# A change to a kernel

A Trainium2 kernel in Tile for eight cores. Each change is traced through the code before it is run; then its result is given, and at the end why.

## The inputs

From the reference program:

~~~python
D_MODEL = 2048
BATCH = 1
SEQ = 256
DEPTH = 1
DEC_BATCH = 1
DEC_SEQ = 256
PAST_LEN = 128
GRID_W = 64
NA_HEADS = 8
NA_HEAD_DIM = 128
NA_WIN_H = 8
NA_WIN_W = 16
MLA_HEADS = 8
Q_LORA = 512
KV_LORA = 512
NOPE_DIM = 128
ROPE_DIM = 64
V_DIM = 128
ROPE_BASE = 10000.0
Q_BLOCK = 128
N_EXPERTS = 16
EC_CAPACITY = 2
EXPERT_FF = 1024
EPS = 1e-6
NA_WIDTH = NA_HEADS * NA_HEAD_DIM
MLA_WIDTH = MLA_HEADS * V_DIM
MIX_WIDTH = NA_WIDTH + MLA_WIDTH
QK_DIM = NOPE_DIM + ROPE_DIM
P_TOTAL = 3 * NA_WIDTH + Q_LORA + KV_LORA + ROPE_DIM
SPLITS = (NA_WIDTH, 2 * NA_WIDTH, 3 * NA_WIDTH, 3 * NA_WIDTH + Q_LORA, 3 * NA_WIDTH + Q_LORA + KV_LORA)
kernel_name = 'hymba_na_mla_expert_choice_encoder'
_drawn_inputs = setup_float32
def setup_float32(seed: int = 0) -> dict:
    key = jax.random.key(0)
    ks = jax.random.split(key, 24)
    f32 = jnp.float32
    L = DEPTH
    def nrm(k, shape, fan_in):
        return jax.random.normal(k, shape, f32) * (fan_in ** -0.5)
    def gain(k, shape):
        return 1.0 + 0.05 * jax.random.normal(k, shape, f32)
    return {
        'x_prompt': jax.random.normal(ks[0], (BATCH, SEQ, D_MODEL), f32),
        'x_sample': jax.random.normal(ks[1], (DEC_BATCH, DEC_SEQ, D_MODEL), f32),
        'norm1_g': gain(ks[2], (L, D_MODEL)),
        'w_in': nrm(ks[3], (L, D_MODEL, P_TOTAL), D_MODEL),
        'na_q_norm': gain(ks[4], (L, NA_HEAD_DIM)),
        'na_k_norm': gain(ks[5], (L, NA_HEAD_DIM)),
        'na_rpb': 0.02 * jax.random.normal(ks[6], (L, NA_HEADS, 2 * NA_WIN_H - 1, 2 * NA_WIN_W - 1), f32),
        'q_a_norm': gain(ks[7], (L, Q_LORA)),
        'w_q_up': nrm(ks[8], (L, Q_LORA, MLA_HEADS * QK_DIM), Q_LORA),
        'kv_a_norm': gain(ks[9], (L, KV_LORA)),
        'w_kv_up': nrm(ks[10], (L, KV_LORA, MLA_HEADS * (NOPE_DIM + V_DIM)), KV_LORA),
        'mla_qn_norm': gain(ks[11], (L, NOPE_DIM)),
        'mla_qr_norm': gain(ks[12], (L, ROPE_DIM)),
        'mla_kn_norm': gain(ks[13], (L, NOPE_DIM)),
        'mla_kr_norm': gain(ks[14], (L, ROPE_DIM)),
        'na_out_norm': gain(ks[15], (L, NA_WIDTH)),
        'mla_out_norm': gain(ks[16], (L, MLA_WIDTH)),
        'w_out': nrm(ks[17], (L, MIX_WIDTH, D_MODEL), MIX_WIDTH),
        'norm2_g': gain(ks[18], (L, D_MODEL)),
        'w_router': nrm(ks[19], (L, D_MODEL, N_EXPERTS), D_MODEL),
        'w_gate': nrm(ks[20], (L, N_EXPERTS, D_MODEL, EXPERT_FF), D_MODEL),
        'w_up': nrm(ks[21], (L, N_EXPERTS, D_MODEL, EXPERT_FF), D_MODEL),
        'w_down': nrm(ks[22], (L, N_EXPERTS, EXPERT_FF, D_MODEL), EXPERT_FF),
    }
def setup_float32(seed=0):
    import zlib
    import numpy as np
    out = dict(_drawn_inputs(seed))
    spreads = {}
    factors = {'na_rpb': 3.702,
     'mla_qr_norm': 3.684,
     'mla_kr_norm': 3.103,
     'mla_qn_norm': 4.958,
     'mla_kn_norm': 4.629,
     'norm2_g': 2.785}
    for name, (base, spread) in spreads.items():
        noise = np.random.default_rng([zlib.crc32(name.encode()), seed]).standard_normal(out[name].shape)
        drawn = base * np.exp(spread * noise) if base else spread * noise
        out[name] = __import__('jax').numpy.asarray(drawn.astype(out[name].dtype))
    for name, factor in factors.items():
        out[name] = (out[name] * factor).astype(out[name].dtype)
    return out
def setup_inputs():
    return {k: jnp.asarray(v).astype(jnp.bfloat16) for k, v in setup_float32(0).items()}
~~~

## The kernel

This version passes the check below. Parts that the changes do not touch are left out, as marked.

~~~python
import numpy as np
from concourse import bass, mybir
CORES = ("core_a", "core_b", "hbm")
F32 = mybir.dt.float32
BF = mybir.dt.bfloat16
F16 = mybir.dt.float16
F32R = mybir.dt.float32r
ACT = mybir.ActivationFunctionType
ALU = mybir.AluOpType
AX = mybir.AxisListType
EPS = 1e-6
GROUPS = [list(range(8))]
KB = 1024
N_C = 15
CHUNK_AT = ([134 + 4 * i for i in range(N_C)] + [54 + 4 * i for i in range(7)] + [82 + 4 * i for i in range(9)]
            + [34, 38] + [42, 46, 50] + [0, 4, 8, 12])
def input_shard_spec():
    return {
        "na_rpb": (None, CORES, None, None),
        "q_a_norm": (None, ("core_b", "hbm")),
        "kv_a_norm": (None, ("core_b", "hbm")),
        "w_q_up": (None, None, CORES),
# ... lines 23 to 30 left out
def _tables():
    i = np.arange(256)
    inv = (1.0 / (np.float32(10000.0) ** (np.arange(16, dtype=np.float32) / np.float32(16)))).astype(np.float32)
    ar = (i // 64).astype(np.float32)[:, None] * inv
    ac = (i % 64).astype(np.float32)[:, None] * inv
    tab = np.zeros((128, 256), np.float32)
    for d in range(64):
        a = ar if d < 32 else ac
        j = d % 16
        tab[d] = np.cos(a[:, j])
        tab[64 + d] = np.sin(a[:, j]) * (-1.0 if d % 32 < 16 else 1.0)
    eye = np.eye(128, dtype=np.float32)
    dup = (np.arange(128)[:, None] % 64 == np.arange(128)[None, :] % 64).astype(np.float32)
    rsum = (np.arange(128)[:, None] % 16 == np.arange(16)[None, :]).astype(np.float32)
    slot = (np.arange(128) % 32 + 1).astype(np.float32)[:, None]
    erep = np.zeros((128, 8, 2, 128), np.float32)
    for s in range(2):
        for e in range(16):
            for el in range(2):
                if e % 2 == el:
                    c0 = el * 64 + s * 32
                    erep[s * 32 + e, e // 2, s, c0:c0 + 32] = 1.0
    return tab, eye, dup, rsum, slot, erep.reshape(128, 2048)
def kernel(tc, ins, outs):
    nc = tc.nc
    pid = nc.partition_id()
    tab, eye, dup, rsum, slot, erep = _tables()
    erep_t = erep
    iota = np.tile(np.arange(1, 33, dtype=np.float32)[None], (128, 1))
# ... lines 60 to 65 left out
    d_erep = nc.inline_tensor(erep_t, name="c_erep")
# ... lines 67 to 75 left out
    with ExitStack() as ctx:
        sb = ctx.enter_context(tc.tile_pool(name="sb", bufs=1))
        ar = ctx.enter_context(tc.tile_pool(name="ar", bufs=1))
        wk = ctx.enter_context(tc.tile_pool(name="wk", bufs=3))
        def at(off, shape, dt, name, bufs=1):
            return ar.tile(shape, dt, name=name, tag=name, offset=int(off * KB), bufs=bufs)
        psp = ctx.enter_context(tc.tile_pool(name="ps", bufs=8, space=bass.MemoryType.PSUM))
        dr = ctx.enter_context(tc.tile_pool(name="dr", bufs=1, space=bass.MemoryType.DRAM))
        def ps(shape=(128, 512), dt=F32, name="ps"):
            return psp.tile(list(shape), dt, name=name, tag="ps")
        V, S, G, T = nc.vector, nc.scalar, nc.gpsimd, nc.tensor
        mm = T.matmul
        def rsq(out, in_, scale=1.0, bias=0.0):
            S.activation(out=out, in_=in_, func=ACT.Ln, scale=scale, bias=bias)
            S.activation(out=out, in_=out, func=ACT.Exp, scale=-0.5)
        S.preload_act_table_set("natural_log_exp_and_others")
        DEP = mybir.DependencyInfo(mybir.DependencyClass.Sync, mybir.DependencyReason.DATA)
        ORD = mybir.DependencyInfo(mybir.DependencyClass.NoSync, mybir.DependencyReason.DATA)
        win = ins["w_in"][0].rearrange("(k p) n -> p k n", p=128)
        wl = at(54, [128, 16, 128], BF, "wl")
        wpe = at(74, [128, 16, 64], BF, "wpe")
        wqkv = at(34, [128, 3, 16, 128], BF, "wqkv")
        x = at(16, [128, 4, 2048], BF, "x")
        eyef = sb.tile([128, 128], F32, name="eyef")
        gre = sb.tile([18, 128], BF, name="gre")
        grr = sb.tile([2, 128], BF, name="grr")
        grn = sb.tile([22, 128], BF, name="grn")
        S.dma_start(out=gre[0:16], in_=ins["norm1_g"][0].rearrange("(k p) -> k p", p=128))
        G.dma_start(out=eyef[:], in_=d_eye[:, :])
        nc.sync.dma_start(out=wl[:], in_=win[:, :, bass.ds(pid * 128 + 3072, 128)])
        S.dma_start(out=gre[16:17], in_=ins["q_a_norm"][0:1, :])
        S.dma_start(out=gre[17:18], in_=ins["kv_a_norm"][0:1, :])
        S.dma_start(out=grr[0:1, 0:64], in_=ins["mla_qr_norm"][0:1, :])
        S.dma_start(out=grr[1:2, 0:64], in_=ins["mla_kr_norm"][0:1, :])
# ... lines 110 to 113 left out
        eyeb = sb.tile([128, 128], BF, name="eyeb")
        V.tensor_copy(out=eyeb[:], in_=eyef[:])
        eyeh = sb.tile([128, 128], F16, name="eyeh")
        V.tensor_copy(out=eyeh[:], in_=eyef[:])
        owt = sb.tile([128, 72], F32, name="owt")
        G.dma_start(out=owt[:], in_=d_own[bass.ds(pid * 128, 128), :])
        cstt = sb.tile([128, 435], F32, name="cstt")
        G.dma_start(out=cstt[:], in_=d_cst[:, :])
        rpbb = at(91.5, [64, 15, 31], BF, "rpbb")
        G.dma_start(out=rpbb[:], in_=ins["na_rpb"][0].rearrange("o a b -> o (a b)").to_broadcast([64, 465]).rearrange("o (a b) -> o a b", b=31))
        flg, tabo = owt[:, 0:1], owt[:, 1:65]
        esel = owt[0:48, 65:69].rearrange("p (s e) -> p s e", s=2)
        tabt, dupt, rsumt = cstt[:, 0:256], cstt[:, 256:384], cstt[:, 384:400]
        slott, iotat, half8t = cstt[:, 400:401], cstt[:, 401:433], cstt[0:8, 433:435]
# ... lines 128 to 133 left out
        G.dma_start(out=grn[0:16], in_=ins["norm2_g"][0].rearrange("(k p) -> k p", p=128))
# ... lines 135 to 138 left out
        wo = at(46, [128, 16, 256], BF, "wo")
        wr = sb.tile([128, 2, 16], BF, name="wr")
        g2o = sb.tile([128, 2], BF, name="g2o")
        onesb = sb.tile([128, 128], BF, name="onesb")
        V.memset(onesb[:], 1.0)
        onesf = sb.tile([128, 128], F32, name="onesf")
        V.memset(onesf[:], 1.0)
        c8 = sb.tile([8, 128], F32, name="c8")
# ... lines 147 to 154 left out
        def push(count, after=None):
            for _ in range(count):
                n = len(stream)
                if n >= len(order):
                    return
                src = order[n]
                t = ar.tile([128, 2048], BF, name="wch", tag="wch%d" % n, offset=CHUNK_AT[n % len(CHUNK_AT)] * KB)
                i = nc.sync.dma_start(out=t[:].rearrange("p (k f) -> p k f", f=src.shape[2]), in_=src)
                if after is not None:
                    tc.add_manual_dep(i.ins, after.ins.name, DEP, reason="pace")
                    after = None
                if len(prev) >= 2:
                    tc.add_manual_dep(i.ins, prev[-2].ins.name, DEP, reason="pace")
                prev.append(i)
                stream.append(t)
        g1c = sb.tile([128, 18], F32, name="g1c")
        p = ps((128, 18), BF)
        T.transpose(p[:], gre[:], eyeb[:18, :18])
        V.tensor_copy(out=g1c[:], in_=p[:])
        g1b = g1c[:, 0:16].unsqueeze(2).to_broadcast([128, 16, 128])
        lhi = wl
        llo = at(58, [128, 16, 128], BF, "llo")
        for k in range(0, 16, 4):
            ks = slice(k, k + 4)
            lf = at(118, [128, 4, 128], F32, "f5", 2)
            V.tensor_tensor(out=lf[:], in0=wl[:, ks], in1=g1b[:, ks], op=ALU.mult)
            S.copy(out=lhi[:, ks], in_=lf[:])
            V.tensor_tensor(out=llo[:, ks], in0=lf[:], in1=lhi[:, ks], op=ALU.subtract)
        gl = sb.tile([128, 1], F32, name="gl")
        V.tensor_tensor(out=gl[:], in0=g1c[:, 17:18], in1=g1c[:, 16:17], op=ALU.subtract)
        V.scalar_tensor_tensor(out=gl[:], in0=gl[:], scalar=flg, in1=g1c[:, 16:17], op0=ALU.mult, op1=ALU.add)
        ssq = sb.tile([128, 4], F32, name="ssq")
        junk = at(70, [128, 2048], BF, "junk")
        xT = at(0, [128, 16, 512], BF, "xT")
        lat_ps = ps()
        ne = 0
        for s in range(2):
            for t in (2 * s, 2 * s + 1):
                for k in range(0, 16, 8):
                    p = ps((128, 8, 128), BF)
                    for kk in range(8):
                        T.transpose(p[:, kk], x[:, t, (k + kk) * 128:(k + kk + 1) * 128], eyeb[:])
                    if k == 0:
                        S.copy(out=xT[:, k:k + 8, t * 128:(t + 1) * 128], in_=p[:])
                    else:
                        V.tensor_copy(out=xT[:, k:k + 8, t * 128:(t + 1) * 128], in_=p[:])
            n = 0
            for w in (lhi, llo):
                for k in range(16):
                    mm(lat_ps[:, s * 256:(s + 1) * 256], lhsT=w[:, k], rhs=xT[:, k, s * 256:(s + 1) * 256], start=n == 0, stop=n == 31)
                    n += 1
        gsw = grr[:, 64:128].rearrange("o (a b c) -> o a b c", a=2, b=2)
        gsr = grr[:, 0:64].rearrange("o (a b c) -> o a b c", a=2, b=2)
        for b in range(2):
            V.tensor_copy(out=gsw[:, :, b], in_=gsr[:, :, 1 - b])
        grc = sb.tile([128, 2], F32, name="grc")
        p = ps((128, 2), BF)
        T.transpose(p[:], grr[:], eyeb[:2, :2])
        V.tensor_copy(out=grc[:], in_=p[:])
        tk = sb.tile([128, 64], F32, name="tk")
        V.tensor_scalar(out=tk[:], in0=tabo, scalar1=grc[:, 1:2], scalar2=None, op0=ALU.mult)
        g1b6 = g1c[:, 0:16].unsqueeze(2).to_broadcast([128, 16, 64])
        phi = at(62, [128, 16, 128], BF, "phi")
        plo = at(66, [128, 16, 128], BF, "plo")
        for k in range(0, 16, 8):
            ks = slice(k, k + 8)
            pf = at(118, [128, 8, 64], F32, "f5", 2)
            V.tensor_tensor(out=pf[:], in0=wpe[:, ks], in1=g1b6[:, ks], op=ALU.mult)
            S.copy(out=phi[:, ks, 0:64], in_=pf[:])
            V.tensor_tensor(out=plo[:, ks, 0:64], in0=pf[:], in1=phi[:, ks, 0:64], op=ALU.subtract)
        for t in (phi, plo):
            tv = t[:].rearrange("p k (h a b c) -> p k h a b c", h=2, a=2, b=2)
            for b in range(2):
                for a in range(2):
                    G.tensor_copy(out=tv[:, :, 1, a, b], in_=tv[:, :, 0, a, 1 - b])
        payf = at(78, [128, 512], F32, "payf")
        pay = payf[:].bitcast(BF)
        lg = at(118, [128, 512], F32, "f5", 2)
        V.tensor_scalar(out=lg[:], in0=lat_ps[:], scalar1=gl[:], scalar2=None, op0=ALU.mult)
        lsq = at(122, [128, 512], BF, "b5", 2)
        S.activation(out=lsq[:], in_=lat_ps[:], func=ACT.Square)
        V.tensor_copy(out=pay[:, 0:512], in_=lg[:])
        V.tensor_tensor(out=pay[:, 512:1024], in0=lg[:], in1=pay[:, 0:512], op=ALU.subtract)
        p = ps((1, 512))
        mm(p[:], lhsT=onesb[:, 0:1], rhs=lsq[:], start=True, stop=True)
        pay2 = at(112.5, [1, 512], F32, "pay2")
        S.copy(out=pay2[:], in_=p[:])
        for t in range(4):
            S.activation(out=junk[:], in_=x[:, t], func=ACT.Square, accum_out=ssq[:, t:t + 1])
        ms1 = sb.tile([128, 4], F32, name="ms1")
        V.tensor_scalar(out=ms1[:], in0=ssq[:], scalar1=1.0 / 2048, scalar2=EPS, op0=ALU.mult, op1=ALU.add)
        r1 = sb.tile([128, 4], F32, name="r1")
        rsq(r1[:], ms1[:])
        p = ps((1, 512))
        for t in range(4):
            mm(p[:, t * 128:(t + 1) * 128], lhsT=ms1[:, t:t + 1], rhs=eyef[:], start=True, stop=True)
        eps1 = at(114.5, [1, 512], BF, "eps1")
        V.tensor_scalar(out=eps1[:], in0=p[:], scalar1=EPS, scalar2=None, op0=ALU.mult)
        xres = sb.tile([128, 2, 512], BF, name="xres")
        G.tensor_copy(out=xres[:], in_=xT[:, bass.ds(pid * 2, 2), :])
        xTo = at(76, [128, 16, 64], BF, "xTo")
        V.tensor_copy(out=xTo[:], in_=xT[:, :, bass.ds(pid * 64, 64)])
        eps1o = sb.tile([1, 64], BF, name="eps1o")
        V.tensor_copy(out=eps1o[:], in_=eps1[:, bass.ds(pid * 64, 64)])
        kp = ps((128, 64))
        n = 0
        for w in (phi, plo):
            for k in range(16):
                mm(kp[:], lhsT=w[:, k], rhs=xTo[:, k], start=n == 0, stop=n == 31)
                n += 1
        kpt = sb.tile([128, 64], F32, name="kpt")
        V.tensor_tensor(out=kpt[:], in0=kp[:], in1=tk[:], op=ALU.mult)
        kps = sb.tile([64, 64], F32, name="kps")
        S.activation(out=kps[:], in_=kp[0:64], func=ACT.Square, scale=0.125)
        kd = ps((128, 64))
        mm(kd[:], lhsT=dupt, rhs=kpt[:], start=True, stop=True)
        km = ps((128, 64))
        mm(km[:], lhsT=onesf[0:64, :], rhs=kps[:], start=True, stop=False)
        mm(km[:], lhsT=onesb[0:1, :], rhs=eps1o[:], start=False, stop=True)
        kr = sb.tile([128, 64], F32, name="kr")
        rsq(kr[:], km[:])
        kpay = at(80, [128, 64], F32, "kpay")
        kpay_i = V.tensor_tensor(out=kpay[:], in0=kd[:], in1=kr[:], op=ALU.mult)
# ... lines 278 to 281 left out
        with tc.collective(replica_groups=GROUPS, shared_outs=[lallf[:], lss[:], kall[:]], sems=3) as cc:
# ... lines 283 to 286 left out
            cc.wait_inc(cc.sems[1], i1, acquire=[lss[:]])
            cc.wait_inc(cc.sems[2], i2, acquire=[kall[:]])
        gw = wqkv[:].bitcast(F16)
        V.tensor_tensor(out=gw[:, 0], in0=wqkv[:, 0], in1=g1b, op=ALU.mult)
        for i in (1, 2):
            G.tensor_tensor(out=gw[:, i], in0=wqkv[:, i], in1=g1b, op=ALU.mult)
        rp = at(70, [64, 15, 128], BF, "rp")
        V.memset(rp[:], 0.0)
        V.tensor_copy(out=rp[:, :, 48:79], in_=rpbb[:])
        dscr = dr.tile([64 * 1920], BF, name="dscr")
        G.dma_start(out=dscr[:].rearrange("(a b) -> a b", a=64), in_=rp[:].rearrange("p a b -> p (a b)"))
        bias = at(90.5, [128, 2, 4, 64], BF, "bias")
        for rq in range(4):
            base = (7 - rq) * 128 + 63
            src = bass.AP(tensor=dscr[:].tensor, offset=dscr[:].offset + base, ap=[[1919, 64], [128, 4], [1, 64]])
            G.dma_start(out=bias[(rq % 2) * 64:(rq % 2) * 64 + 64, rq // 2], in_=src)
        gc = sb.tile([128, 22], F32, name="gc")
        p = ps((128, 22), BF)
        T.transpose(p[:], grn[:], eyeb[:22, :22])
        V.tensor_copy(out=gc[:], in_=p[:])
        tq = sb.tile([128, 256], F32, name="tq")
        V.tensor_scalar(out=tq[:], in0=tabt, scalar1=grc[:, 0:1], scalar2=None, op0=ALU.mult)
        half8b = sb.tile([8, 2], BF, name="half8b")
        V.tensor_copy(out=half8b[:], in_=half8t)
        eselb = sb.tile([48, 2, 2], BF, name="eselb")
        V.tensor_copy(out=eselb[:], in_=esel)
        onesr = sb.tile([128, 128], F32R, name="onesr")
        V.tensor_copy(out=onesr[:], in_=onesf[:])
# ... lines 315 to 321 left out
        G.tensor_copy(out=wqp[:, :, 0:64], in_=wq[:, :, 128:192])
# ... lines 323 to 326 left out
        push(N_C, after=kpay_i)
# ... lines 328 to 331 left out
        def nsq(raw, dt, scale, K=128):
            sq = at(92.5 if dt == BF else 94.5, [K, 512], dt, "sqb" if dt == BF else "sqf", 2)
            S.activation(out=sq[:], in_=raw[0:K], func=ACT.Square, scale=scale)
            return sq
        def nmm(sq, ones, epsrow, K=128):
            m = ps()
            mm(m[:], lhsT=ones[0:K, :], rhs=sq[:], start=True, stop=False)
            mm(m[:], lhsT=onesb[0:1, :], rhs=epsrow[:], start=False, stop=True)
            return m
        def nrr(m):
            rr = at(98.5, [128, 512], F32, "rr", 2)
            rsq(rr[:], m[:])
            return rr
        def nfin(raw, gain, rr, out):
            V.scalar_tensor_tensor(out=out, in0=raw[:], scalar=gain, in1=rr[:], op0=ALU.mult, op1=ALU.mult)
        def soft(sp, biased, scale):
            nm = wk.tile([128, 2], F32, name="nm", tag="nm")
            e = at(108.5, [128, 2, 256], F16, "e", 2)
            sm = wk.tile([128, 2], F32, name="sm", tag="sm")
# ... lines 351 to 366 left out
        def trans(e):
            tp = ps((128, 2, 2, 128), F16)
            for q in range(2):
                for kt in range(2):
                    T.transpose(tp[:, kt, q], e[:, q, kt * 128:(kt + 1) * 128], eyeh[:])
            pT = at(106.5, [128, 2, 256], F16, "pT", 2)
            V.tensor_copy(out=pT[:], in_=tp[:].rearrange("p a q c -> p a (q c)"))
            return pT
        def pv_mm(op, vt, pT, s):
            for kt in range(2):
                mm(op[:, s * 256:(s + 1) * 256], lhsT=vt[:, 2 * s + kt], rhs=pT[:, kt], start=kt == 0, stop=kt == 1)
        def o_fin(op, gcol, o_sb, ssrow):
            sq = at(122, [128, 512], BF, "b5", 2)
            S.activation(out=sq[:], in_=op[:], func=ACT.Square)
            V.tensor_scalar(out=o_sb, in0=op[:], scalar1=gcol, scalar2=None, op0=ALU.mult)
            p = ps((1, 512))
            mm(p[:], lhsT=onesb[:, 0:1], rhs=sq[:], start=True, stop=True)
            V.tensor_copy(out=ssrow, in_=p[:])
        def up(wts, base):
            out = ps()
            n = 0
            for k in range(4):
                for h in range(2):
                    mm(out[:], lhsT=wts(k), rhs=lall[:, base + k, h * 512:(h + 1) * 512], start=n == 0, stop=n == 7)
                    n += 1
            return out
# ... lines 393 to 396 left out
        ossall = [at(130 + 2 * i, [8, 512], F32, "ossall%d" % i) for i in range(2)]
        with tc.manual_schedule(engines={mybir.EngineType.PE}):
# ... lines 399 to 434 left out
            lssb = sb.tile([8, 512], BF, name="lssb")
            V.tensor_copy(out=lssb[:], in_=lss[:])
            eps2 = []
            for i in range(2):
                D = ps((1, 512))
# ... lines 440 to 454 left out
            rkv = sb.tile([128, 4], F32, name="rkv")
# ... lines 456 to 491 left out
        oall = [at(8 * i, [128, 8, 512], F16, "oall%d" % i) for i in range(2)]
        rns = []
        for i, (o_, ss_) in enumerate(((ona, ossn), (omla, ossm))):
            with tc.collective(replica_groups=GROUPS, shared_outs=[oall[i][:], ossall[i][:]], sems=2) as cc:
                i0 = cc.remote_dma_broadcast_einops(oall[i][:], o_[:], remote_sem=cc.sems[0], repeat="R p f -> S p R f")
                i1 = cc.remote_dma_broadcast_einops(ossall[i][:], ss_[:], remote_sem=cc.sems[1], repeat="R p f -> S (R p) f")
# ... lines 498 to 500 left out
        wr2 = sb.tile([128, 2, 16], F32, name="wr2")
        G.tensor_tensor(out=wr2[:], in0=wr[:], in1=g2o[:].unsqueeze(2).to_broadcast([128, 2, 16]), op=ALU.mult)
        tA = at(42, [128, 2, 512], F32, "tA")
        hT = at(20, [128, 2, 512], F32, "hT")
        hTb = at(24, [128, 2, 512], BF, "hTb")
        lp = ps((16, 512))
        hs = ps((1, 512))
        for i in range(2):
            m = ps()
            mm(m[:], lhsT=c8[:], rhs=ossall[i][:], start=True, stop=True)
            rn = at(16 + 2 * i, [128, 512], F32, "rn%d" % i)
            V.tensor_scalar(out=rn[:], in0=m[:], scalar1=EPS, scalar2=None, op0=ALU.add)
            rsq(rn[:], rn[:])
            for h in range(2):
                a = ps()
                for k in range(8):
                    mm(a[:], lhsT=wo[:, i * 8 + k, h * 128:(h + 1) * 128], rhs=oall[i][:, k], start=k == 0, stop=k == 7)
                t1 = at(118, [128, 512], F32, "f5", 2)
                V.tensor_tensor(out=t1[:], in0=a[:], in1=rn[:], op=ALU.mult)
                if i == 0:
                    G.tensor_tensor(out=tA[:, h], in0=t1[:], in1=xres[:, h], op=ALU.add)
                else:
                    V.tensor_tensor(out=hT[:, h], in0=t1[:], in1=tA[:, h], op=ALU.add)
                    hsq = at(122, [128, 512], BF, "b5", 2)
                    S.activation(out=hsq[:], in_=hT[:, h], func=ACT.Square)
                    S.copy(out=hTb[:, h], in_=hT[:, h])
                    mm(lp[:], lhsT=wr2[:, h], rhs=hT[:, h], start=h == 0, stop=h == 1)
                    mm(hs[:], lhsT=onesb[:, 0:1], rhs=hsq[:], start=h == 0, stop=h == 1)
        lpay = at(28, [16, 512], F32, "lpay")
        V.tensor_copy(out=lpay[:], in_=lp[:])
        hpay = at(30, [1, 512], F32, "hpay")
        S.copy(out=hpay[:], in_=hs[:])
# ... lines 533 to 537 left out
        S.copy(out=hown[:], in_=hp[:])
# ... lines 539 to 558 left out
        r2 = sb.tile([128, 4], F32, name="r2")
        V.tensor_scalar(out=r2[:], in0=lg_ps[:, :, 16], scalar1=1.0 / 2048, scalar2=EPS, op0=ALU.mult, op1=ALU.add)
        rsq(r2[:], r2[:])
        aff = sb.tile([128, 4, 16], F32, name="aff")
        V.tensor_tensor(out=aff[:], in0=lg_ps[:, :, 0:16], in1=r2[:].unsqueeze(2).to_broadcast([128, 4, 16]), op=ALU.mult)
        mx = sb.tile([128, 4], F32, name="mx")
        V.tensor_reduce(out=mx[:], in_=aff[:], axis=AX.X, op=ALU.max)
        V.tensor_tensor(out=aff[:], in0=aff[:], in1=mx[:].unsqueeze(2).to_broadcast([128, 4, 16]), op=ALU.subtract)
        last_exp = S.activation(out=aff[:], in_=aff[:], func=ACT.Exp)
        pre = S.preload_act_table_set("silu_and_others")
        tc.add_manual_dep(pre.ins, last_exp.ins.name, ORD, reason="order")
        V.tensor_reduce(out=mx[:], in_=aff[:], axis=AX.X, op=ALU.add)
        V.reciprocal(out=mx[:], in_=mx[:])
        V.tensor_tensor(out=aff[:], in0=aff[:], in1=mx[:].unsqueeze(2).to_broadcast([128, 4, 16]), op=ALU.mult)
# ... lines 573 to 580 left out
        m8 = sb.tile([48, 8], F32, name="m8")
# ... lines 582 to 586 left out
        V.tensor_scalar(out=mask[:], in0=work[:], scalar1=-1.0, scalar2=None, op0=ALU.is_equal)
        posf = at(23, [48, 256], F32, "posf")
        V.tensor_tensor_scan(out=posf[:], data0=mask[:], data1=mask[:], initial=0.0, op0=ALU.add, op1=ALU.bypass)
        posb = sb.tile([48, 256], BF, name="posb")
        V.tensor_tensor(out=posb[:], in0=posf[:], in1=mask[:], op=ALU.mult)
        ow_ps = ps((128, 4, 2))
# ... lines 593 to 595 left out
        ow = sb.tile([128, 4, 2], F32, name="ow")
        V.tensor_copy(out=ow[:], in_=ow_ps[:])
# ... lines 598 to 615 left out
        for kq in range(8):
# ... lines 617 to 625 left out
            if kq == 0:
# ... lines 627 to 632 left out
                rg = sb.tile([128, 4, 3], F32, name="rg")
# ... lines 634 to 638 left out
                slv = sb.tile([128, 2], F32, name="slv")
# ... lines 640 to 642 left out
        erept = at(54, [48, 2048], BF, "erept")
        G.dma_start(out=erept[:], in_=d_erep[0:48, :])
# ... lines 645 to 659 left out
        P = at(58, [128, 8, 2, 256], BF, "P")
        for R in range(8):
            p = ps((128, 2, 256))
            for s in range(2):
                mm(p[:, s], lhsT=erept[:, R * 256 + s * 128:R * 256 + (s + 1) * 128], rhs=posb[:], start=True, stop=True)
            V.tensor_scalar(out=P[:, R], in0=p[:], scalar1=slott, scalar2=None, op0=ALU.is_equal)
# ... lines 666 to 698 left out
~~~

## The check

Each version is built for the chip and then run in the instruction-level simulator with its race detector on. The run must end, and the outputs must be finite and agree with the reference within bounds. A version can fail by a data race, a semaphore race, a deadlock, NaN or inf, wrong values, a read of memory that it has not written, or a refusal by the build. The simulator fills memory that was never written with NaN and refuses most reads of bytes that still belong to an earlier tile. Tile gives a tile its slot at its first write; tiles of one tag take their slots in the order in which the code first writes them, while other ready work may be reordered; a deadlock over slots is found when the kernel is built.

## Change 1, to the kernel above

~~~diff
--- before.py
+++ after.py
@@ -43,19 +43,11 @@
     dup = (np.arange(128)[:, None] % 64 == np.arange(128)[None, :] % 64).astype(np.float32)
     rsum = (np.arange(128)[:, None] % 16 == np.arange(16)[None, :]).astype(np.float32)
     slot = (np.arange(128) % 32 + 1).astype(np.float32)[:, None]
-    erep = np.zeros((128, 8, 2, 128), np.float32)
-    for s in range(2):
-        for e in range(16):
-            for el in range(2):
-                if e % 2 == el:
-                    c0 = el * 64 + s * 32
-                    erep[s * 32 + e, e // 2, s, c0:c0 + 32] = 1.0
-    return tab, eye, dup, rsum, slot, erep.reshape(128, 2048)
+    return tab, eye, dup, rsum, slot
 def kernel(tc, ins, outs):
     nc = tc.nc
     pid = nc.partition_id()
-    tab, eye, dup, rsum, slot, erep = _tables()
-    erep_t = erep
+    tab, eye, dup, rsum, slot = _tables()
     iota = np.tile(np.arange(1, 33, dtype=np.float32)[None], (128, 1))
     half8 = np.zeros((128, 2), np.float32)
     half8[:4, 0] = 1 / 512.0
@@ -63,7 +55,6 @@
     d_eye = nc.inline_tensor(eye, name="c_eye")
     cst = np.concatenate([tab, dup, rsum, slot, iota, half8], axis=1)
     d_cst = nc.inline_tensor(np.ascontiguousarray(cst), name="c_cst")
-    d_erep = nc.inline_tensor(erep_t, name="c_erep")
     own = np.zeros((8, 128, 72), np.float32)
     for c in range(8):
         own[c, :, 0] = float(c >= 4)
@@ -167,114 +158,160 @@
                     tc.add_manual_dep(i.ins, prev[-2].ins.name, DEP, reason="pace")
                 prev.append(i)
                 stream.append(t)
+        rp = at(94.5, [64, 15, 128], BF, "rp")
+        G.memset(rp[:], 0.0)
+        G.tensor_copy(out=rp[:, :, 48:79], in_=rpbb[:])
+        dscr = dr.tile([64 * 1920], BF, name="dscr")
+        G.dma_start(out=dscr[:].rearrange("(a b) -> a b", a=64), in_=rp[:].rearrange("p a b -> p (a b)"))
+        bias = at(90.5, [128, 2, 4, 64], BF, "bias")
+        for rq in range(4):
+            base = (7 - rq) * 128 + 63
+            src = bass.AP(tensor=dscr[:].tensor, offset=dscr[:].offset + base, ap=[[1919, 64], [128, 4], [1, 64]])
+            G.dma_start(out=bias[(rq % 2) * 64:(rq % 2) * 64 + 64, rq // 2], in_=src)
+        gsw = grr[:, 64:128].rearrange("o (a b c) -> o a b c", a=2, b=2)
+        gsr = grr[:, 0:64].rearrange("o (a b c) -> o a b c", a=2, b=2)
         g1c = sb.tile([128, 18], F32, name="g1c")
-        p = ps((128, 18), BF)
-        T.transpose(p[:], gre[:], eyeb[:18, :18])
-        V.tensor_copy(out=g1c[:], in_=p[:])
         g1b = g1c[:, 0:16].unsqueeze(2).to_broadcast([128, 16, 128])
+        g1b6 = g1c[:, 0:16].unsqueeze(2).to_broadcast([128, 16, 64])
         lhi = wl
         llo = at(58, [128, 16, 128], BF, "llo")
-        for k in range(0, 16, 4):
-            ks = slice(k, k + 4)
-            lf = at(118, [128, 4, 128], F32, "f5", 2)
-            V.tensor_tensor(out=lf[:], in0=wl[:, ks], in1=g1b[:, ks], op=ALU.mult)
-            S.copy(out=lhi[:, ks], in_=lf[:])
-            V.tensor_tensor(out=llo[:, ks], in0=lf[:], in1=lhi[:, ks], op=ALU.subtract)
         gl = sb.tile([128, 1], F32, name="gl")
-        V.tensor_tensor(out=gl[:], in0=g1c[:, 17:18], in1=g1c[:, 16:17], op=ALU.subtract)
-        V.scalar_tensor_tensor(out=gl[:], in0=gl[:], scalar=flg, in1=g1c[:, 16:17], op0=ALU.mult, op1=ALU.add)
         ssq = sb.tile([128, 4], F32, name="ssq")
         junk = at(70, [128, 2048], BF, "junk")
         xT = at(0, [128, 16, 512], BF, "xT")
-        lat_ps = ps()
-        ne = 0
-        for s in range(2):
-            for t in (2 * s, 2 * s + 1):
-                for k in range(0, 16, 8):
-                    p = ps((128, 8, 128), BF)
-                    for kk in range(8):
-                        T.transpose(p[:, kk], x[:, t, (k + kk) * 128:(k + kk + 1) * 128], eyeb[:])
-                    if k == 0:
-                        S.copy(out=xT[:, k:k + 8, t * 128:(t + 1) * 128], in_=p[:])
-                    else:
-                        V.tensor_copy(out=xT[:, k:k + 8, t * 128:(t + 1) * 128], in_=p[:])
-            n = 0
-            for w in (lhi, llo):
-                for k in range(16):
-                    mm(lat_ps[:, s * 256:(s + 1) * 256], lhsT=w[:, k], rhs=xT[:, k, s * 256:(s + 1) * 256], start=n == 0, stop=n == 31)
-                    n += 1
-        gsw = grr[:, 64:128].rearrange("o (a b c) -> o a b c", a=2, b=2)
-        gsr = grr[:, 0:64].rearrange("o (a b c) -> o a b c", a=2, b=2)
-        for b in range(2):
-            V.tensor_copy(out=gsw[:, :, b], in_=gsr[:, :, 1 - b])
         grc = sb.tile([128, 2], F32, name="grc")
-        p = ps((128, 2), BF)
-        T.transpose(p[:], grr[:], eyeb[:2, :2])
-        V.tensor_copy(out=grc[:], in_=p[:])
         tk = sb.tile([128, 64], F32, name="tk")
-        V.tensor_scalar(out=tk[:], in0=tabo, scalar1=grc[:, 1:2], scalar2=None, op0=ALU.mult)
-        g1b6 = g1c[:, 0:16].unsqueeze(2).to_broadcast([128, 16, 64])
         phi = at(62, [128, 16, 128], BF, "phi")
         plo = at(66, [128, 16, 128], BF, "plo")
-        for k in range(0, 16, 8):
-            ks = slice(k, k + 8)
-            pf = at(118, [128, 8, 64], F32, "f5", 2)
-            V.tensor_tensor(out=pf[:], in0=wpe[:, ks], in1=g1b6[:, ks], op=ALU.mult)
-            S.copy(out=phi[:, ks, 0:64], in_=pf[:])
-            V.tensor_tensor(out=plo[:, ks, 0:64], in0=pf[:], in1=phi[:, ks, 0:64], op=ALU.subtract)
-        for t in (phi, plo):
-            tv = t[:].rearrange("p k (h a b c) -> p k h a b c", h=2, a=2, b=2)
-            for b in range(2):
-                for a in range(2):
-                    G.tensor_copy(out=tv[:, :, 1, a, b], in_=tv[:, :, 0, a, 1 - b])
         payf = at(78, [128, 512], F32, "payf")
         pay = payf[:].bitcast(BF)
-        lg = at(118, [128, 512], F32, "f5", 2)
-        V.tensor_scalar(out=lg[:], in0=lat_ps[:], scalar1=gl[:], scalar2=None, op0=ALU.mult)
-        lsq = at(122, [128, 512], BF, "b5", 2)
-        S.activation(out=lsq[:], in_=lat_ps[:], func=ACT.Square)
-        V.tensor_copy(out=pay[:, 0:512], in_=lg[:])
-        V.tensor_tensor(out=pay[:, 512:1024], in0=lg[:], in1=pay[:, 0:512], op=ALU.subtract)
-        p = ps((1, 512))
-        mm(p[:], lhsT=onesb[:, 0:1], rhs=lsq[:], start=True, stop=True)
-        pay2 = at(112.5, [1, 512], F32, "pay2")
-        S.copy(out=pay2[:], in_=p[:])
-        for t in range(4):
-            S.activation(out=junk[:], in_=x[:, t], func=ACT.Square, accum_out=ssq[:, t:t + 1])
-        ms1 = sb.tile([128, 4], F32, name="ms1")
-        V.tensor_scalar(out=ms1[:], in0=ssq[:], scalar1=1.0 / 2048, scalar2=EPS, op0=ALU.mult, op1=ALU.add)
-        r1 = sb.tile([128, 4], F32, name="r1")
-        rsq(r1[:], ms1[:])
-        p = ps((1, 512))
-        for t in range(4):
-            mm(p[:, t * 128:(t + 1) * 128], lhsT=ms1[:, t:t + 1], rhs=eyef[:], start=True, stop=True)
-        eps1 = at(114.5, [1, 512], BF, "eps1")
-        V.tensor_scalar(out=eps1[:], in0=p[:], scalar1=EPS, scalar2=None, op0=ALU.mult)
-        xres = sb.tile([128, 2, 512], BF, name="xres")
-        G.tensor_copy(out=xres[:], in_=xT[:, bass.ds(pid * 2, 2), :])
-        xTo = at(76, [128, 16, 64], BF, "xTo")
-        V.tensor_copy(out=xTo[:], in_=xT[:, :, bass.ds(pid * 64, 64)])
-        eps1o = sb.tile([1, 64], BF, name="eps1o")
-        V.tensor_copy(out=eps1o[:], in_=eps1[:, bass.ds(pid * 64, 64)])
-        kp = ps((128, 64))
-        n = 0
-        for w in (phi, plo):
+        lfs = {}
+        def lf_mul(i):
+            lfs[i] = at(118, [128, 4, 128], F32, "f5", 2)
+            V.tensor_tensor(out=lfs[i][:], in0=wl[:, 4 * i:4 * i + 4], in1=g1b[:, 4 * i:4 * i + 4], op=ALU.mult)
+            S.copy(out=lhi[:, 4 * i:4 * i + 4], in_=lfs[i][:])
+        def lf_lo(i):
+            V.tensor_tensor(out=llo[:, 4 * i:4 * i + 4], in0=lfs[i][:], in1=lhi[:, 4 * i:4 * i + 4], op=ALU.subtract)
+        xps = {}
+        def x_tr(t):
+            for h in range(2):
+                p = ps((128, 8, 128), BF)
+                for kk in range(8):
+                    T.transpose(p[:, kk], x[:, t, (h * 8 + kk) * 128:(h * 8 + kk + 1) * 128], eyeb[:])
+                xps[t, h] = p
+        def x_ev(t):
+            S.copy(out=xT[:, 0:8, t * 128:(t + 1) * 128], in_=xps[t, 0][:])
+            V.tensor_copy(out=xT[:, 8:16, t * 128:(t + 1) * 128], in_=xps[t, 1][:])
+        def pf_mul(i):
+            lfs[i] = at(118, [128, 8, 64], F32, "f5", 2)
+            ks = slice(8 * i, 8 * i + 8)
+            V.tensor_tensor(out=lfs[i][:], in0=wpe[:, ks], in1=g1b6[:, ks], op=ALU.mult)
+            S.copy(out=phi[:, ks, 0:64], in_=lfs[i][:])
+        def pf_lo(i):
+            ks = slice(8 * i, 8 * i + 8)
+            V.tensor_tensor(out=plo[:, ks, 0:64], in0=lfs[i][:], in1=phi[:, ks, 0:64], op=ALU.subtract)
+        lat_ps = ps()
+        def lat(s, hl):
+            w = (lhi, llo)[hl]
             for k in range(16):
-                mm(kp[:], lhsT=w[:, k], rhs=xTo[:, k], start=n == 0, stop=n == 31)
-                n += 1
-        kpt = sb.tile([128, 64], F32, name="kpt")
-        V.tensor_tensor(out=kpt[:], in0=kp[:], in1=tk[:], op=ALU.mult)
-        kps = sb.tile([64, 64], F32, name="kps")
-        S.activation(out=kps[:], in_=kp[0:64], func=ACT.Square, scale=0.125)
-        kd = ps((128, 64))
-        mm(kd[:], lhsT=dupt, rhs=kpt[:], start=True, stop=True)
-        km = ps((128, 64))
-        mm(km[:], lhsT=onesf[0:64, :], rhs=kps[:], start=True, stop=False)
-        mm(km[:], lhsT=onesb[0:1, :], rhs=eps1o[:], start=False, stop=True)
-        kr = sb.tile([128, 64], F32, name="kr")
-        rsq(kr[:], km[:])
-        kpay = at(80, [128, 64], F32, "kpay")
-        kpay_i = V.tensor_tensor(out=kpay[:], in0=kd[:], in1=kr[:], op=ALU.mult)
+                mm(lat_ps[:, s * 256:(s + 1) * 256], lhsT=w[:, k], rhs=xT[:, k, s * 256:(s + 1) * 256],
+                   start=hl == 0 and k == 0, stop=hl == 1 and k == 15)
+        def payload(s):
+            a = slice(s * 256, (s + 1) * 256)
+            b = slice(512 + s * 256, 512 + (s + 1) * 256)
+            V.tensor_scalar(out=pay[:, a], in0=lat_ps[:, a], scalar1=gl[:], scalar2=None, op0=ALU.mult)
+            V.scalar_tensor_tensor(out=pay[:, b], in0=lat_ps[:, a], scalar=gl[:], in1=pay[:, a], op0=ALU.mult, op1=ALU.subtract)
+        E3 = {mybir.EngineType.PE, mybir.EngineType.DVE, mybir.EngineType.Activation}
+        with tc.manual_schedule(engines=E3):
+            p = ps((128, 18), BF)
+            T.transpose(p[:], gre[:], eyeb[:18, :18])
+            V.tensor_copy(out=g1c[:], in_=p[:])
+            lf_mul(0)
+            lf_mul(1)
+            lf_lo(0)
+            x_tr(0)
+            x_tr(1)
+            lf_mul(2)
+            lf_lo(1)
+            x_ev(0)
+            lf_mul(3)
+            x_ev(1)
+            lf_lo(2)
+            lf_lo(3)
+            lat(0, 0)
+            x_tr(2)
+            lat(0, 1)
+            x_ev(2)
+            x_tr(3)
+            for b in range(2):
+                V.tensor_copy(out=gsw[:, :, b], in_=gsr[:, :, 1 - b])
+            pf_mul(0)
+            x_ev(3)
+            lat(1, 0)
+            pf_lo(0)
+            pf_mul(1)
+            pf_lo(1)
+            V.tensor_tensor(out=gl[:], in0=g1c[:, 17:18], in1=g1c[:, 16:17], op=ALU.subtract)
+            V.scalar_tensor_tensor(out=gl[:], in0=gl[:], scalar=flg, in1=g1c[:, 16:17], op0=ALU.mult, op1=ALU.add)
+            payload(0)
+            for i in range(2):
+                for t in (phi, plo):
+                    tv = t[:, 8 * i:8 * i + 8].rearrange("p k (h a b c) -> p k h a b c", h=2, a=2, b=2)
+                    for b in range(2):
+                        for a in range(2):
+                            G.tensor_copy(out=tv[:, :, 1, a, b], in_=tv[:, :, 0, a, 1 - b])
+            xTo = at(76, [128, 16, 64], BF, "xTo")
+            V.tensor_copy(out=xTo[:], in_=xT[:, :, bass.ds(pid * 64, 64)])
+            lat(1, 1)
+            for t in range(3):
+                S.activation(out=junk[:], in_=x[:, t], func=ACT.Square, accum_out=ssq[:, t:t + 1])
+            payload(1)
+            lsq = at(122, [128, 512], BF, "b5", 2)
+            S.activation(out=lsq[:], in_=lat_ps[:], func=ACT.Square)
+            p = ps((128, 2), BF)
+            T.transpose(p[:], grr[:], eyeb[:2, :2])
+            V.tensor_copy(out=grc[:], in_=p[:])
+            V.tensor_scalar(out=tk[:], in0=tabo, scalar1=grc[:, 1:2], scalar2=None, op0=ALU.mult)
+            kp = ps((128, 64))
+            n = 0
+            for w in (phi, plo):
+                for k in range(16):
+                    mm(kp[:], lhsT=w[:, k], rhs=xTo[:, k], start=n == 0, stop=n == 31)
+                    n += 1
+            p = ps((1, 512))
+            mm(p[:], lhsT=onesb[:, 0:1], rhs=lsq[:], start=True, stop=True)
+            pay2 = at(112.5, [1, 512], F32, "pay2")
+            S.copy(out=pay2[:], in_=p[:])
+            S.activation(out=junk[:], in_=x[:, 3], func=ACT.Square, accum_out=ssq[:, 3:4])
+            kpt = sb.tile([128, 64], F32, name="kpt")
+            V.tensor_tensor(out=kpt[:], in0=kp[:], in1=tk[:], op=ALU.mult)
+            kps = sb.tile([64, 64], F32, name="kps")
+            S.activation(out=kps[:], in_=kp[0:64], func=ACT.Square, scale=0.125)
+            kd = ps((128, 64))
+            mm(kd[:], lhsT=dupt, rhs=kpt[:], start=True, stop=True)
+            ms1 = sb.tile([128, 4], F32, name="ms1")
+            V.tensor_scalar(out=ms1[:], in0=ssq[:], scalar1=1.0 / 2048, scalar2=EPS, op0=ALU.mult, op1=ALU.add)
+            p = ps((1, 512))
+            for t in range(4):
+                mm(p[:, t * 128:(t + 1) * 128], lhsT=ms1[:, t:t + 1], rhs=eyef[:], start=True, stop=True)
+            eps1 = at(114.5, [1, 512], BF, "eps1")
+            V.tensor_scalar(out=eps1[:], in0=p[:], scalar1=EPS, scalar2=None, op0=ALU.mult)
+            eps1o = sb.tile([1, 64], BF, name="eps1o")
+            V.tensor_copy(out=eps1o[:], in_=eps1[:, bass.ds(pid * 64, 64)])
+            km = ps((128, 64))
+            mm(km[:], lhsT=onesf[0:64, :], rhs=kps[:], start=True, stop=False)
+            mm(km[:], lhsT=onesb[0:1, :], rhs=eps1o[:], start=False, stop=True)
+            kr = sb.tile([128, 64], F32, name="kr")
+            rsq(kr[:], km[:])
+            gw = wqkv[:].bitcast(F16)
+            V.tensor_tensor(out=gw[:, 0], in0=wqkv[:, 0], in1=g1b, op=ALU.mult)
+            kpay = at(80, [128, 64], F32, "kpay")
+            kpay_i = V.tensor_tensor(out=kpay[:], in0=kd[:], in1=kr[:], op=ALU.mult)
+            V.tensor_tensor(out=gw[:, 1], in0=wqkv[:, 1], in1=g1b, op=ALU.mult)
+            r1 = sb.tile([128, 4], F32, name="r1")
+            rsq(r1[:], ms1[:])
+            for k in range(16):
+                S.activation(out=gw[:, 2, k], in_=wqkv[:, 2, k], func=ACT.Copy, scale=g1c[:, k:k + 1])
         lallf = at(16, [128, 8, 512], F32, "lall")
         lall = lallf[:].bitcast(BF)
         kall = at(32, [128, 8, 64], F32, "kall")
@@ -286,32 +323,21 @@
             cc.wait_inc(cc.sems[0], i0, acquire=[lallf[:]])
             cc.wait_inc(cc.sems[1], i1, acquire=[lss[:]])
             cc.wait_inc(cc.sems[2], i2, acquire=[kall[:]])
-        gw = wqkv[:].bitcast(F16)
-        V.tensor_tensor(out=gw[:, 0], in0=wqkv[:, 0], in1=g1b, op=ALU.mult)
-        for i in (1, 2):
-            G.tensor_tensor(out=gw[:, i], in0=wqkv[:, i], in1=g1b, op=ALU.mult)
-        rp = at(70, [64, 15, 128], BF, "rp")
-        V.memset(rp[:], 0.0)
-        V.tensor_copy(out=rp[:, :, 48:79], in_=rpbb[:])
-        dscr = dr.tile([64 * 1920], BF, name="dscr")
-        G.dma_start(out=dscr[:].rearrange("(a b) -> a b", a=64), in_=rp[:].rearrange("p a b -> p (a b)"))
-        bias = at(90.5, [128, 2, 4, 64], BF, "bias")
-        for rq in range(4):
-            base = (7 - rq) * 128 + 63
-            src = bass.AP(tensor=dscr[:].tensor, offset=dscr[:].offset + base, ap=[[1919, 64], [128, 4], [1, 64]])
-            G.dma_start(out=bias[(rq % 2) * 64:(rq % 2) * 64 + 64, rq // 2], in_=src)
+        xres = sb.tile([128, 2, 512], BF, name="xres")
+        G.tensor_copy(out=xres[:], in_=xT[:, bass.ds(pid * 2, 2), :])
+        pin = tc.keep_in_program_order
         gc = sb.tile([128, 22], F32, name="gc")
         p = ps((128, 22), BF)
-        T.transpose(p[:], grn[:], eyeb[:22, :22])
-        V.tensor_copy(out=gc[:], in_=p[:])
+        pin(T.transpose(p[:], grn[:], eyeb[:22, :22]))
+        pin(V.tensor_copy(out=gc[:], in_=p[:]))
         tq = sb.tile([128, 256], F32, name="tq")
-        V.tensor_scalar(out=tq[:], in0=tabt, scalar1=grc[:, 0:1], scalar2=None, op0=ALU.mult)
+        G.tensor_scalar(out=tq[:], in0=tabt, scalar1=grc[:, 0:1], scalar2=None, op0=ALU.mult)
         half8b = sb.tile([8, 2], BF, name="half8b")
-        V.tensor_copy(out=half8b[:], in_=half8t)
+        pin(V.tensor_copy(out=half8b[:], in_=half8t))
         eselb = sb.tile([48, 2, 2], BF, name="eselb")
-        V.tensor_copy(out=eselb[:], in_=esel)
+        pin(V.tensor_copy(out=eselb[:], in_=esel))
         onesr = sb.tile([128, 128], F32R, name="onesr")
-        V.tensor_copy(out=onesr[:], in_=onesf[:])
+        pin(V.tensor_copy(out=onesr[:], in_=onesf[:]))
         for h in range(2):
             b = bias[h * 64:h * 64 + 64].rearrange("p q r c -> p (q r) c")
             G.affine_select(out=b[:, :, 0:48], in_=b[:, :, 0:48], pattern=[[0, 8], [1, 48]], compare_op=ALU.is_ge,
@@ -381,7 +407,7 @@
             V.tensor_scalar(out=o_sb, in0=op[:], scalar1=gcol, scalar2=None, op0=ALU.mult)
             p = ps((1, 512))
             mm(p[:], lhsT=onesb[:, 0:1], rhs=sq[:], start=True, stop=True)
-            V.tensor_copy(out=ssrow, in_=p[:])
+            S.copy(out=ssrow, in_=p[:])
         def up(wts, base):
             out = ps()
             n = 0
@@ -493,8 +519,8 @@
         rns = []
         for i, (o_, ss_) in enumerate(((ona, ossn), (omla, ossm))):
             with tc.collective(replica_groups=GROUPS, shared_outs=[oall[i][:], ossall[i][:]], sems=2) as cc:
+                i1 = cc.remote_dma_broadcast_einops(ossall[i][:], ss_[:], remote_sem=cc.sems[1], repeat="R p f -> S (R p) f")
                 i0 = cc.remote_dma_broadcast_einops(oall[i][:], o_[:], remote_sem=cc.sems[0], repeat="R p f -> S p R f")
-                i1 = cc.remote_dma_broadcast_einops(ossall[i][:], ss_[:], remote_sem=cc.sems[1], repeat="R p f -> S (R p) f")
                 cc.wait_inc(cc.sems[0], i0, acquire=[oall[i][:]])
                 cc.wait_inc(cc.sems[1], i1, acquire=[ossall[i][:]])
         push(11)
@@ -505,27 +531,36 @@
         hTb = at(24, [128, 2, 512], BF, "hTb")
         lp = ps((16, 512))
         hs = ps((1, 512))
-        for i in range(2):
-            m = ps()
-            mm(m[:], lhsT=c8[:], rhs=ossall[i][:], start=True, stop=True)
-            rn = at(16 + 2 * i, [128, 512], F32, "rn%d" % i)
-            V.tensor_scalar(out=rn[:], in0=m[:], scalar1=EPS, scalar2=None, op0=ALU.add)
-            rsq(rn[:], rn[:])
+        with tc.manual_schedule(engines={mybir.EngineType.PE}):
+            for i in range(2):
+                acc = []
+                if i == 1:
+                    m = ps()
+                    mm(m[:], lhsT=c8[:], rhs=ossall[i][:], start=True, stop=True)
+                for h in range(2):
+                    a = ps()
+                    for k in range(8):
+                        mm(a[:], lhsT=wo[:, i * 8 + k, h * 128:(h + 1) * 128], rhs=oall[i][:, k], start=k == 0, stop=k == 7)
+                    acc.append(a)
+                    if i == 0 and h == 0:
+                        m = ps()
+                        mm(m[:], lhsT=c8[:], rhs=ossall[i][:], start=True, stop=True)
+                rn = at(16 + 2 * i, [128, 512], F32, "rn%d" % i)
+                V.tensor_scalar(out=rn[:], in0=m[:], scalar1=EPS, scalar2=None, op0=ALU.add)
+                rsq(rn[:], rn[:])
+                for h in range(2):
+                    t1 = at(118, [128, 512], F32, "f5", 2)
+                    V.tensor_tensor(out=t1[:], in0=acc[h][:], in1=rn[:], op=ALU.mult)
+                    if i == 0:
+                        G.tensor_tensor(out=tA[:, h], in0=t1[:], in1=xres[:, h], op=ALU.add)
+                    else:
+                        V.tensor_tensor(out=hT[:, h], in0=t1[:], in1=tA[:, h], op=ALU.add)
             for h in range(2):
-                a = ps()
-                for k in range(8):
-                    mm(a[:], lhsT=wo[:, i * 8 + k, h * 128:(h + 1) * 128], rhs=oall[i][:, k], start=k == 0, stop=k == 7)
-                t1 = at(118, [128, 512], F32, "f5", 2)
-                V.tensor_tensor(out=t1[:], in0=a[:], in1=rn[:], op=ALU.mult)
-                if i == 0:
-                    G.tensor_tensor(out=tA[:, h], in0=t1[:], in1=xres[:, h], op=ALU.add)
-                else:
-                    V.tensor_tensor(out=hT[:, h], in0=t1[:], in1=tA[:, h], op=ALU.add)
-                    hsq = at(122, [128, 512], BF, "b5", 2)
-                    S.activation(out=hsq[:], in_=hT[:, h], func=ACT.Square)
-                    S.copy(out=hTb[:, h], in_=hT[:, h])
-                    mm(lp[:], lhsT=wr2[:, h], rhs=hT[:, h], start=h == 0, stop=h == 1)
-                    mm(hs[:], lhsT=onesb[:, 0:1], rhs=hsq[:], start=h == 0, stop=h == 1)
+                hsq = at(122, [128, 512], BF, "b5", 2)
+                S.activation(out=hsq[:], in_=hT[:, h], func=ACT.Square)
+                S.copy(out=hTb[:, h], in_=hT[:, h])
+                mm(lp[:], lhsT=wr2[:, h], rhs=hT[:, h], start=h == 0, stop=h == 1)
+                mm(hs[:], lhsT=onesb[:, 0:1], rhs=hsq[:], start=h == 0, stop=h == 1)
         lpay = at(28, [16, 512], F32, "lpay")
         V.tensor_copy(out=lpay[:], in_=lp[:])
         hpay = at(30, [1, 512], F32, "hpay")
@@ -589,6 +624,8 @@
         V.tensor_tensor_scan(out=posf[:], data0=mask[:], data1=mask[:], initial=0.0, op0=ALU.add, op1=ALU.bypass)
         posb = sb.tile([48, 256], BF, name="posb")
         V.tensor_tensor(out=posb[:], in0=posf[:], in1=mask[:], op=ALU.mult)
+        posd = dr.tile([48 * 256], BF, name="posd")
+        G.dma_start(out=posd[:].rearrange("(a b) -> a b", a=48), in_=posb[:])
         ow_ps = ps((128, 4, 2))
         for t in range(4):
             s, q = t // 2, t % 2
@@ -640,8 +677,15 @@
                 V.tensor_copy(out=slv[:, 0:1], in_=sl_ps[:, 0:1])
                 V.tensor_copy(out=slv[0:64, 1:2], in_=sl_ps[0:64, 1:2])
                 V.tensor_copy(out=slv[64:128, 1:2], in_=sl_ps[64:128, 2:3])
-        erept = at(54, [48, 2048], BF, "erept")
-        G.dma_start(out=erept[:], in_=d_erep[0:48, :])
+        P = at(54, [128, 8, 2, 256], BF, "P")
+        G.memset(P[:], 0.0)
+        pbc = at(62, [128, 8, 256], BF, "pbc")
+        for el in range(2):
+            for s in range(2):
+                a = el * 64 + s * 32
+                src = bass.AP(tensor=posd[:].tensor, offset=posd[:].offset + (s * 32 + el) * 256, ap=[[0, 32], [512, 8], [1, 256]])
+                G.dma_start(out=pbc[a:a + 32], in_=src)
+                V.tensor_scalar(out=P[a:a + 32, :, s], in0=pbc[a:a + 32], scalar1=slott[a:a + 32], scalar2=None, op0=ALU.is_equal)
         hid = at(66, [128, 1024], BF, "hid")
         for nh in range(2):
             sg = at(118, [128, 512], F32, "f5", 2)
@@ -657,12 +701,6 @@
                 S.copy(out=hidT[:, k4 * 4:k4 * 4 + 4], in_=p[:])
             else:
                 V.tensor_copy(out=hidT[:, k4 * 4:k4 * 4 + 4], in_=p[:])
-        P = at(58, [128, 8, 2, 256], BF, "P")
-        for R in range(8):
-            p = ps((128, 2, 256))
-            for s in range(2):
-                mm(p[:, s], lhsT=erept[:, R * 256 + s * 128:R * 256 + (s + 1) * 128], rhs=posb[:], start=True, stop=True)
-            V.tensor_scalar(out=P[:, R], in0=p[:], scalar1=slott, scalar2=None, op0=ALU.is_equal)
         dn = [ps() for _ in range(4)]
         seq = [(k, n4) for k in range(5) for n4 in range(4)] + [(k, n4) for n4 in range(4) for k in range(5, 8)]
         ye = at(70, [128, 8, 256], BF, "ye")
~~~

### Trace

1. Hunks, in order.
- `_tables` and `kernel` lose `erep`, `erep_t` and `d_erep`.
- `rp` moves from 70 to 94.5. Its memset and copy go to `G`, and the `dscr`/`bias` block moves up.
- The front end becomes helpers issued inside `tc.manual_schedule(engines=E3)`, touching tags `f5`, `ps` and `b5` and tiles `wl`, `llo`, `xT`, `phi`, `plo`, `pay`, `xTo`, `gw`.
- `xres` moves below the first collective. `gw` goes to `V` and `S`.
- `gc`, `half8b`, `eselb` and `onesr` are pinned; `tq` goes to `G`.
- `ssrow` is copied by `S`. The output broadcasts swap order.
- The output projection keeps accumulators in `acc` under a PE schedule.
- `posd` in DRAM and `pbc` at 62 replace the `erept` matmuls; `P` moves to 54.

2. Removed names. The printed uses of `erep`, `erep_t`, `d_erep` and `erept` all disappear together. `_tables` returns five values and five are unpacked. Closed.

3. Does `rp` at 94.5 meet a live tile? It takes 15*128*2 = 3840 bytes, 94.5 to 98.25. `rpbb` ends at 91.5 + 930 bytes, about 92.41; `bias` is 90.5 to 91.5; `sqb` is 92.5 to 94.5. `sqf` starts at 94.5 and is first used after the collective, so it waits for the DMA that reads `rp`. Chunks at 94 and above are pushed later. The memset covers all of `rp` before the copy into columns 48 to 78, so every byte sent to `dscr` is written. Closed.

4. Can the `f5` tag, with two slots, lock under a fixed order? The `V` order is mul0, mul1, lo0, mul2, lo1, ev0, mul3, ev1, lo2, lo3, later pf0, pf_lo0, pf1, pf_lo1. mul2 needs mul0's slot, whose last reader lo0 is earlier on `V`. mul3 needs lo1, pf0 needs lo2 and pf1 needs lo3, all earlier. `lfs[0]` is overwritten by `pf_mul(0)` only after `lf_lo(0)`. No cycle.

5. Is `lhi = wl` still sound? `lf_mul(i)` reads `wl[:, 4i:4i+4]` and then `S.copy` writes the same slice from `lfs[i]`. `lf_lo(i)` reads it afterwards. The slices for i = 0, 1, 3 are disjoint, and all four copies precede `lat(0, 0)`. Sound.

6. PSUM slots in the front end: eight. By first write: `g1c`'s tile, four tiles of `x_tr(0)` and `x_tr(1)`, `lat_ps`, two of `x_tr(2)`, two of `x_tr(3)`. The first is freed by the `g1c` copy. The ninth and tenth take slots freed by that copy and by `x_ev(0)`; both stand earlier in `S` and `V` order than any work needing `x_tr(3)`. Then `p` for `grr`, `kp`, `p`, `kd`, `p`, `km` follow as transposes drain. No cycle.

7. Does accumulation in `lat_ps` survive? The `start=True` matmuls are `lat(0,0)` at k = 0 and `lat(1,0)` at k = 0. By the Trainium skill on PSUM, a `first_mm` clears the written bits of the whole 2 KiB bank on its quadrants, but not data. PE order is lat(0,0), x_tr(2), lat(0,1), x_tr(3), lat(1,0), lat(1,1). The s = 0 group has had its 32 matmuls before the second clear, so nothing later accumulates into it. The x transposes write other banks. The s = 1 group has no clear inside it. The values hold.

8. Do `payload(0)` and `lat(1, 1)` collide in that bank? The read is by `V` of columns 0:256 and the write is by PE of columns 256:512. They belong to one tile, and Tile orders two engines on one bank of a tensor, so PE waits for `payload(0)`. That instruction needs `lat(0,1)`, `lat(1,0)` and `gl`, all earlier in issue order. `lsq` on `S` against `payload(1)` is ordered the same way. Closed with no loop of waits.

9. `payload` arithmetic: high = bf16(lat*gl), low = lat*gl − high. The old code computed the same through `lg`. Each instruction has one PSUM tensor input. Columns 0:256, 256:512, 512:768 and 768:1024 are all written.

10. Cross-engine order with `G`. The eight `G` copies into `phi` and `plo` need `pf_mul` and `pf_lo` for both halves, issued before. `kp` comes later on PE. The second-half columns 64:128 of all 16 k are written: i = 0 covers 0 to 7, i = 1 covers 8 to 15. `grr[:, 64:128]` is written by the gsw copies before its transpose. `xTo` follows `x_ev(3)`. `ssq` columns 0 to 2 and then 3 are written before `ms1`. `eps1o` precedes `km`. Everything read has a writer.

11. `gw`: `V` writes planes 0 and 1, `S` writes plane 2 in 16 blocks of [128,128] with `scale=g1c[:, k:k+1]`. The Trainium skill allows a [128,1] scale operand on an ACTIVATE and names Copy among functions in every table set. In place, element for element, 2 bytes to 2 bytes. Legal as far as printed.

12. `xres` moved after the collective: does anything overwrite `xT` (0 to 16 KiB) first? `lallf` covers 16 to 32 and `kall` 32 to 34. Later users of 0 to 16, such as `oall` and the chunks at 0, 4, 8 and 12, must wait for `xT`'s release, which includes this read. The data are intact.

13. Pins: `gc`, `half8b`, `eselb` and `onesr` read constants loaded earlier and depend on nothing later. `tq` on `G` has only SBUF operands. `ssrow` through `S` reads PSUM and writes SBUF, allowed. The broadcasts keep `i0` with `sems[0]` and `i1` with `sems[1]`, so no increment can satisfy the wrong wait.

14. Output projection slots: first writes are a00, m0, a01, m1, a10, a11, then `lp`, `hs`: eight tiles, fitting eight banks even if nothing is freed. Earlier tiles drain independently. `t1` takes `f5` slots that `G` or `V` frees. `lp` and `hs` accumulate in separate banks over h = 0, 1.

15. `P`: bytes 8*2*256*2 = 8 KiB, 54 to 62. `pbc` is 4 KiB, 62 to 66. `hid` starts at 66. The pair fills the same 54 to 66 that `erept` and the old `P` filled. Whether a left-out later tile reuses 54 is not printed.

16. `pbc` indices: row = s*32 + el + 2R. For s=0, el=0 rows are 0 to 14; for s=1, el=1, 33 to 47; the last element is 47*256+255, inside 48*256. The old `erep` put expert e = 2R+el at partitions el*64+s*32 onward, and zero elsewhere; `slott` is at least 1, so zero compared false. The memset plus four 32-partition compares gives identical values. Start partitions 0, 32, 64, 96 match for input, scalar and output. All 48 rows of `posb` are written by the product, and the old matmul already consumed them all.

17. Is `posd` written before it is read? The reads use `bass.AP(tensor=posd[:].tensor, ...)`, naming the tile's tensor, so Tile sees the DRAM dependency on the write and waits for its completion, as the Trainium skill requires between dependent DMAs. The memset of `P` and the compares overlap in a tracked tile.

18. Weighing: no step produced a fault. The riskiest new access is the DRAM round trip through `posd`, closed by the `tensor=posd[:].tensor` dependency and the index range of step 16. Next is the fixed three-engine order, closed by steps 4, 6 and 10. The residue is left-out lines and the Copy with a pointer scale. The forecast is that the version passes.

Verdict before the run: it passes the check (chance of passing: 77 in 100).

### Result

The version passed the check.

## Why change 1 passed

A near version read memory that it had not written, or went out of bounds:

~~~text
concourse.bass_interp.WorkerFailure: Worker process crashed during simulation: 1 (exit code 1), 2 (exit code 1), 3 (exit code 1), 4 (exit code 1), 5 (exit code 1), 6 (exit code 1), 7 (exit code 1), 8 (exit code 1)
Worker 1 raised RuntimeError: Attempt to read data for sbuf tensor xT_184 (id: 34) accessed memory that's partially uninitialized
(The other workers' errors are in this exception's `raised`, and on stderr.)
~~~

From that version to this one:

~~~diff
--- before.py
+++ after.py
@@ -244,9 +244,9 @@
             x_ev(2)
             x_tr(3)
-            lat(1, 0)
             for b in range(2):
                 V.tensor_copy(out=gsw[:, :, b], in_=gsr[:, :, 1 - b])
             pf_mul(0)
             x_ev(3)
+            lat(1, 0)
             pf_lo(0)
             pf_mul(1)
@@ -255,4 +255,10 @@
             V.scalar_tensor_tensor(out=gl[:], in0=gl[:], scalar=flg, in1=g1c[:, 16:17], op0=ALU.mult, op1=ALU.add)
             payload(0)
+            for i in range(2):
+                for t in (phi, plo):
+                    tv = t[:, 8 * i:8 * i + 8].rearrange("p k (h a b c) -> p k h a b c", h=2, a=2, b=2)
+                    for b in range(2):
+                        for a in range(2):
+                            G.tensor_copy(out=tv[:, :, 1, a, b], in_=tv[:, :, 0, a, 1 - b])
             xTo = at(76, [128, 16, 64], BF, "xTo")
             V.tensor_copy(out=xTo[:], in_=xT[:, :, bass.ds(pid * 64, 64)])
@@ -307,10 +313,4 @@
             for k in range(16):
                 S.activation(out=gw[:, 2, k], in_=wqkv[:, 2, k], func=ACT.Copy, scale=g1c[:, k:k + 1])
-        for i in range(2):
-            for t in (phi, plo):
-                tv = t[:, 8 * i:8 * i + 8].rearrange("p k (h a b c) -> p k h a b c", h=2, a=2, b=2)
-                for b in range(2):
-                    for a in range(2):
-                        G.tensor_copy(out=tv[:, :, 1, a, b], in_=tv[:, :, 0, a, 1 - b])
         lallf = at(16, [128, 8, 512], F32, "lall")
         lall = lallf[:].bitcast(BF)
~~~

The easiest place to break is the hand-written order inside `tc.manual_schedule(engines=E3)`. `lat(1, 0)` reads `xT[:, k, 256:512]` for each `k`. Columns 256:384 come from `x_ev(2)` and columns 384:512 only from `x_ev(3)`.

The near version wrote `lat(1, 0)` after `x_tr(3)` but before `x_ev(3)`. Under Tile a read depends on the writes traced before it, so nothing made PE wait for the later copies, and columns 384:512 held unwritten bytes. The message names tile `xT_184` as "partially uninitialized", which fits: three of the four token blocks were traced before it, and of the two this matmul reads one was not. The message does not name the reading instruction; among the lines that differ, `lat(1, 0)` is the only reader of `xT`, and it moves across a write.

Here `x_ev(3)` stands before `lat(1, 0)`, so the dependency exists and both halves are written first. The rule comes from the message and the code's order.

The same near version placed the `G.tensor_copy` loop after the block, behind the `kp` matmuls, which read all 128 columns of `phi` and `plo`; columns 64:128 would also be unwritten. No message shows that one: not run. Here the loop stands before `kp`.

On a chip. No chip run of this version is shown, and a pass in the simulator leaves that open.

The trace in hindsight. The forecast was right. Step 10 came nearest: it counts columns 64:128 of all 16 `k` in `phi` and `plo` as written before `kp`, which is one of the two repairs. The other is touched only sideways: step 10 says "`xTo` follows `x_ev(3)`" and step 7 lists the PE order, but neither asks who writes `xT` columns 384:512 before `lat(1, 0)`. Step 18 ranked `posd` riskiest instead.

Step 13 says the pinned four "read constants loaded earlier"; `gc` reads `grn`, whose rows 0 to 15 are `norm2_g`, and `onesr` reads `onesf`, made by `V.memset`. Step 10 says "the eight `G` copies", but the new loop makes sixteen, eight for each half of `k`; the old loop made eight. Step 5 lists the slices "i = 0, 1, 3" and leaves out i = 2, which is disjoint from them too. The other recounted numbers hold. The pass settles the slot orders when the kernel is built, and the `Copy` with a pointer scale and the `posd` round trip in the simulator. Step 15 rested partly on left-out lines.

To carry over. When straight-line code is recut into helpers and interleaved by hand, check for each read that every slice it covers is written by a call placed earlier; here `lat(1, 0)` needs both `x_ev(2)` and `x_ev(3)`.
